# A change to a kernel

A Trainium2 kernel in Tile for eight cores. Each change is traced through the code before it is run; then its result is given, and at the end why.

## The inputs

From the reference program:

~~~python
D_MODEL = 1024
BATCH = 1
SEQ = 256
DEPTH = 1
HEAD_DIM = 64
MOBA_HEADS = D_MODEL // 128
MOBA_WIDTH = MOBA_HEADS * HEAD_DIM
DIFF_HEADS = D_MODEL // 256
DIFF_QK_WIDTH = DIFF_HEADS * 2 * HEAD_DIM
DIFF_VDIM = 2 * HEAD_DIM
DIFF_WIDTH = DIFF_HEADS * DIFF_VDIM
MIX_WIDTH = MOBA_WIDTH + DIFF_WIDTH
IN_WIDTH = 4 * MOBA_WIDTH + 2 * DIFF_QK_WIDTH + 2 * DIFF_WIDTH
MOBA_BLOCK = 256
MOBA_TOPK = 3
MOBA_QCHUNK = 32
DIFF_QBLOCK = 128
NORM_EPS = 1e-6
NEG_INF = -1e30
kernel_name = "hymba_moba_diffattn_alibi_block"
_drawn_inputs = setup_float32
def setup_float32(seed: int = 0) -> dict:
    key = jax.random.key(0)
    ks = jax.random.split(key, 13)
    f32 = jnp.float32
    nrm = lambda k, shape: jax.random.normal(k, shape, dtype=f32)
    return {
        "x": nrm(ks[0], (BATCH, SEQ, D_MODEL)),
        "norm_g": 1.0 + 0.02 * nrm(ks[1], (DEPTH, D_MODEL)),
        "w_in": nrm(ks[2], (DEPTH, D_MODEL, IN_WIDTH)) * D_MODEL ** -0.5,
        "moba_q_norm": 1.0 + 0.02 * nrm(ks[3], (DEPTH, HEAD_DIM)),
        "moba_k_norm": 1.0 + 0.02 * nrm(ks[4], (DEPTH, HEAD_DIM)),
        "diff_q_norm": 1.0 + 0.02 * nrm(ks[5], (DEPTH, HEAD_DIM)),
        "diff_k_norm": 1.0 + 0.02 * nrm(ks[6], (DEPTH, HEAD_DIM)),
        "lambda_q1": 0.1 * nrm(ks[7], (DEPTH, HEAD_DIM)),
        "lambda_k1": 0.1 * nrm(ks[8], (DEPTH, HEAD_DIM)),
        "lambda_q2": 0.1 * nrm(ks[9], (DEPTH, HEAD_DIM)),
        "lambda_k2": 0.1 * nrm(ks[10], (DEPTH, HEAD_DIM)),
        "diff_subln": 1.0 + 0.02 * nrm(ks[11], (DEPTH, DIFF_VDIM)),
        "w_out": nrm(ks[12], (DEPTH, MIX_WIDTH, D_MODEL)) * MIX_WIDTH ** -0.5,
    }
def setup_float32(seed=0):
    import zlib
    import numpy as np
    out = dict(_drawn_inputs(seed))
    spreads = {}
    factors = {'norm_g': 4.009,
     'moba_q_norm': 8.0,
     'moba_k_norm': 8.0,
     'diff_q_norm': 8.0,
     'diff_k_norm': 8.0,
     'lambda_q1': 25.992,
     'lambda_k1': 40.624,
     'lambda_q2': 21.78,
     'lambda_k2': 32.977,
     'diff_subln': 24.467}
    for name, (base, spread) in spreads.items():
        noise = np.random.default_rng([zlib.crc32(name.encode()), seed]).standard_normal(out[name].shape)
        drawn = base * np.exp(spread * noise) if base else spread * noise
        out[name] = __import__('jax').numpy.asarray(drawn.astype(out[name].dtype))
    for name, factor in factors.items():
        out[name] = (out[name] * factor).astype(out[name].dtype)
    return out
def setup_inputs():
    return {k: jnp.asarray(v).astype(jnp.bfloat16) for k, v in setup_float32(0).items()}
~~~

## The kernel

This version passes the check below.

~~~python
import numpy as np
import concourse.bass as bass
from concourse import mybir
BF = mybir.dt.bfloat16
F16 = mybir.dt.float16
F32 = mybir.dt.float32
F32R = mybir.dt.float32r
ALU = mybir.AluOpType
ACT = mybir.ActivationFunctionType
AX = mybir.AxisListType
ET = mybir.EngineType
GROUPS = [list(range(8))]
EPS = 1e-6
LAMBDA_INIT = 0.2
NEG = -1e30
WS = 16.0
def input_shard_spec():
    return {
        "w_in": (None, None, "core_a"),
        "w_out": (None, None, ("core_a", "core_b", "hbm")),
    }
def _core_table():
    rows = np.zeros((8, 128, 8), np.float32)
    for i in range(8):
        f, j = divmod(i, 4)
        if f == 0:
            s0, s1 = 2.0 ** -(2 * j + 1), 2.0 ** -(2 * j + 2)
        else:
            s0 = s1 = 2.0 ** (-2.0 * (j + 1))
        rows[i, :, 0] = f
        rows[i, :, 1] = 1 - f
        rows[i, :, 2] = s0
        rows[i, :, 3] = s1
        rows[i, :, 4] = f / 128.0
        rows[i, :, 5] = f * EPS + (1 - f)
    return rows
def kernel(tc, ins, outs):
    nc = tc.nc
    table = nc.inline_tensor(_core_table(), name="core_table")
    with (
        tc.sbuf_pool(name="sb", bufs=1) as sb,
        tc.psum_pool(name="ps", bufs=1) as ps,
        tc.manual_schedule(engines={ET.PE, ET.Activation, ET.DVE, ET.SP, ET.Pool}),
    ):
        _body(tc, nc, ins, outs, table, sb, ps)
def _body(tc, nc, ins, outs, table, sb, ps):
    x, w_in, w_out, out = ins["x"], ins["w_in"], ins["w_out"], outs[0]
    V, S, P, T = nc.vector, nc.scalar, nc.gpsimd, nc.tensor
    S.preload_act_table_set("natural_log_exp_and_others")
    x_sb = sb.tile([128, 2, 1024], BF, name="x_sb")
    for t in range(2):
        nc.sync.dma_start(out=x_sb[:, t, :], in_=x[0, t * 128:(t + 1) * 128, :])
    g8 = sb.tile([128, 8], BF, name="g8")
    nc.sync.dma_start(out=g8[:], in_=ins["norm_g"][0].rearrange("(p c) -> p c", c=8))
    lamv = sb.tile([128, 4, 64], BF, name="lamv")
    pid_a = S.partition_id()
    j_a = S.snap(pid_a % 4)
    pid_s = nc.sync.partition_id()
    j_s = nc.sync.snap(pid_s % 4)
    wv = w_in[0].rearrange("(p c) (s j e) -> p c s j e", c=8, s=4, j=4)
    wqk = sb.tile([128, 2, 8, 128], BF, name="wqk")
    wvg = sb.tile([128, 2, 8, 128], BF, name="wvg")
    def load_w(eng, j, s, dst, a=0, b=8):
        eng.dma_start(out=dst[:, a:b, :], in_=wv[:, a:b, s, bass.ds(j, 1), :].rearrange("p c o e -> p c (o e)"))
    for a in (0, 4):
        load_w(S, j_a, 1, wqk[:, 1, :, :], a, a + 4)
    for a in (0, 4):
        load_w(nc.sync, j_s, 0, wqk[:, 0, :, :], a, a + 4)
    ct = sb.tile([128, 8], F32, name="ct")
    nc.sync.dma_start(out=ct[:], in_=table[bass.ds(pid_s, 1), :, :].rearrange("o p k -> (o p) k"))
    for r, nm_ in enumerate(("lambda_q1", "lambda_k1", "lambda_q2", "lambda_k2")):
        nc.sync.dma_start(out=lamv[:, r, :], in_=ins[nm_][:, :].to_broadcast([128, 64]))
    load_w(nc.sync, j_s, 2, wvg[:, 0, :, :])
    load_w(nc.sync, j_s, 3, wvg[:, 1, :, :])
    wo = sb.tile([128, 8, 128], BF, name="wo")
    nc.sync.dma_start(out=wo[:], in_=w_out[0].rearrange("(r p) e -> p r e", p=128))
    zero = sb.tile([128, 128], BF, name="zero")
    V.memset(zero[:], 0.0)
    zwide = sb.tile([128, 512], BF, name="zwide")
    P.memset(zwide[:], 0.0)
    blk = sb.tile([128, 128], BF, name="blk")
    V.memset(blk[:], 0.0)
    V.memset(blk[0:64, 0:64], 1.0)
    V.memset(blk[64:128, 64:128], 1.0)
    one1 = sb.tile([128, 128], BF, name="one1")
    V.memset(one1[:], 1.0)
    ones = sb.tile([128, 128], BF, name="ones")
    V.memset(ones[:], 1.0)
    pid_v = V.partition_id()
    ident = sb.tile([128, 128], F16, name="ident")
    P.memset(ident[:], 1.0)
    P.affine_select(out=ident[:], in_=ident[:], pattern=[[-1, 128]], compare_op=ALU.is_equal, fill=0.0, base=0, channel_multiplier=1)
    identb = sb.tile([128, 128], BF, name="identb")
    V.tensor_copy(identb[:], ident[:])
    rows = sb.tile([5, 128], BF, name="rows")
    for r, nm_ in enumerate(("moba_q_norm", "moba_k_norm", "diff_q_norm", "diff_k_norm")):
        P.dma_start(out=rows[r:r + 1, :].rearrange("o (h d) -> o h d", h=2), in_=ins[nm_][:, :].unsqueeze(1).to_broadcast([1, 2, 64]))
    P.dma_start(out=rows[4:5, :], in_=ins["diff_subln"][:, :])
    dist = sb.tile([128, 256], F32, name="dist")
    P.iota(dist[:], pattern=[[1, 256]], base=-128, channel_multiplier=-1, allow_small_or_imprecise_dtypes=True)
    P.affine_select(out=dist[:, 128:256], in_=dist[:, 128:256], pattern=[[-1, 128]], compare_op=ALU.is_ge, fill=NEG, base=0, channel_multiplier=1)
    bias = sb.tile([128, 2, 256], BF, name="bias")
    lj = sb.tile([128, 2, 64], F32, name="lj")
    ld = sb.tile([128, 2], F32, name="ld")
    le = sb.tile([128, 2], F32, name="le")
    nl1 = sb.tile([128, 1], F32, name="nl1")
    lv = lamv[:].rearrange("p (h o) d -> p h o d", o=2)
    warm_ps = ps.tile([128, 128], F32, name="warm_ps", tag="E")
    def warm(n):
        for _ in range(n):
            T.matmul(warm_ps[:], zero[:], zero[:], start=True, stop=True)
    warm(34)
    sp = sb.tile([128, 2, 2], F32, name="sp")
    ms = sb.tile([128, 2], F32, name="ms")
    me = sb.tile([128, 2], F32, name="me")
    junk = sb.tile([128, 2, 1024], BF, name="junk")
    rstd = sb.tile([128, 2], F32, name="rstd")
    epsd = sb.tile([128, 2, 128], BF, name="epsd")
    xT = sb.tile([128, 8, 256], BF, name="xT")
    xg = sb.tile([128, 8, 256], BF, name="xg")
    xa_ps = [ps.tile([128, 4, 128], BF, name=f"xa_ps{t}", tag=f"A{t}") for t in range(2)]
    xb_ps = [ps.tile([128, 4, 128], BF, name=f"xb_ps{t}", tag=f"B{t}") for t in range(2)]
    g8f = sb.tile([128, 8], F32, name="g8f")
    g8w = sb.tile([128, 8], F32, name="g8w")
    wqkg = sb.tile([128, 2, 8, 128], F16, name="wqkg")
    TS = (slice(0, 128), slice(128, 256))
    CUT = 512
    def sumsq_act(t):
        S.activation(junk[:, t, 0:CUT], x_sb[:, t, 0:CUT], ACT.Square, accum_out=sp[:, t, 0:1])
    def sumsq_dve(t):
        V.scalar_tensor_tensor(out=junk[:, t, CUT:1024], in0=x_sb[:, t, CUT:1024], scalar=1.0, in1=x_sb[:, t, CUT:1024],
                               op0=ALU.mult, op1=ALU.mult, accum_out=sp[:, t, 1:2])
    def x_transpose(t):
        xv = x_sb[:, t, :].rearrange("p (d c) -> p c d", c=8)
        for c in range(8):
            T.transpose((xa_ps if c < 4 else xb_ps)[t][:, c % 4, :], xv[:, c, :], identb[:])
    def w_act(s, c):
        S.activation(wqkg[:, s, c, :], wqk[:, s, c, :], ACT.Copy, scale=g8w[:, c:c + 1])
    def w_dve(s, c):
        V.tensor_scalar(out=wqkg[:, s, c, :], in0=wqk[:, s, c, :], scalar1=g8w[:, c:c + 1], scalar2=None, op0=ALU.mult)
    def w_pool(s, c):
        P.tensor_scalar(out=wqkg[:, s, c, :], in0=wqk[:, s, c, :], scalar1=g8w[:, c:c + 1], scalar2=1.0, op0=ALU.mult, op1=ALU.mult)
    def xg_act(c):
        S.activation(xg[:, c, :], xT[:, c, :], ACT.Copy, scale=g8f[:, c:c + 1])
    def xg_dve(c):
        V.tensor_scalar(out=xg[:, c, :], in0=xT[:, c, :], scalar1=g8f[:, c:c + 1], scalar2=None, op0=ALU.mult)
    def xg_pool(c):
        P.tensor_scalar(out=xg[:, c, :], in0=xT[:, c, :], scalar1=g8f[:, c:c + 1], scalar2=1.0, op0=ALU.mult, op1=ALU.mult)
    x_transpose(0)
    x_transpose(1)
    sumsq_act(0)
    sumsq_dve(0)
    S.copy(xT[:, 0:4, TS[0]], xa_ps[0][:])
    V.tensor_copy(xT[:, 4:8, TS[0]], xb_ps[0][:])
    V.tensor_scalar(out=g8w[:], in0=g8[:], scalar1=WS, scalar2=None, op0=ALU.mult)
    S.copy(xT[:, 0:4, TS[1]], xa_ps[1][:])
    sumsq_dve(1)
    V.tensor_copy(xT[:, 4:8, TS[1]], xb_ps[1][:])
    sumsq_act(1)
    w_pool(1, 0)
    w_pool(1, 1)
    w_dve(1, 2)
    w_dve(1, 3)
    w_pool(1, 4)
    w_act(1, 7)
    w_dve(1, 5)
    w_dve(1, 6)
    V.tensor_tensor(out=ms[:], in0=sp[:, :, 0], in1=sp[:, :, 1], op=ALU.add)
    V.tensor_scalar(out=ms[:], in0=ms[:], scalar1=1.0 / 1024.0, scalar2=EPS, op0=ALU.mult, op1=ALU.add)
    V.tensor_scalar(out=me[:], in0=ms[:], scalar1=64.0 * EPS * WS * WS, scalar2=None, op0=ALU.mult)
    for t in range(2):
        V.tensor_scalar(out=epsd[:, t, :], in0=identb[:], scalar1=me[:, t:t + 1], scalar2=None, op0=ALU.mult)
    V.tensor_copy(g8f[:], g8[:])
    w_pool(0, 0)
    w_act(0, 1)
    w_dve(0, 2)
    w_dve(0, 3)
    small_ps = ps.tile([128, 5], F32, name="small_ps", tag="W")
    k_ps = ps.tile([128, 256], F32, name="k_ps", tag="C")
    q_ps = [ps.tile([128, 128], F32, name=f"q_ps{t}", tag=f"B{t}") for t in range(2)]
    ss_ps = ps.tile([128, 384], F32, name="ss_ps", tag="A0")
    ssq1_ps = ps.tile([128, 128], F32, name="ssq1_ps", tag="D")
    ssk, ssq = ss_ps[:, 0:256], (ss_ps[:, 256:384], ssq1_ps[:])
    KORDER = (0, 1, 2, 3, 4, 7, 5, 6)
    QORDER = (0, 1, 2, 3, 4, 5, 6, 7)
    def proj_q(t, a, b):
        for c in QORDER[a:b]:
            T.matmul(q_ps[t][:], wqkg[:, 0, c, :], xT[:, c, TS[t]], start=(c == QORDER[0]), stop=(c == QORDER[-1]))
    def add_eps(dst, src):
        T.matmul(dst, one1[:], src, start=True, stop=False)
    s_ps = [[None, None], [None, None]]
    p_sb = [sb.tile([128, 2, 128 * (t + 1)], F16, name=f"p_sb{t}") for t in range(2)]
    v_ps = ps.tile([128, 2, 128], F32, name="v_ps", tag="E")
    def score_bias(t, c):
        s_ps[t][c] = ps.tile([128, 128 * (t + 1)], F32, name=f"s_ps{t}{c}", tag=("A1", "D", "W", "A0")[2 * t + c])
        T.matmul(s_ps[t][c][:], ident[:], bias[:, c, 128 - t * 128:256], start=True, stop=False)
    def score(t, c):
        kn = 128 * (t + 1)
        T.matmul(s_ps[t][c][:], qT[c * 64:(c + 1) * 64, TS[t]], kT[c * 64:(c + 1) * 64, 0:kn], start=False, stop=True)
    XORDER = (0, 1, 5, 7, 2, 3, 4, 6)
    def proj_v(t):
        for c in XORDER:
            T.matmul(v_ps[:, t, :], xg[:, c, TS[t]], wvg[:, 0, c, :], start=(c == XORDER[0]), stop=(c == XORDER[-1]))
    cols = sb.tile([128, 5], F32, name="cols")
    gains = sb.tile([128, 4], F32, name="gains")
    gqk = sb.tile([128, 1], F32, name="gqk")
    hgain = sb.tile([128, 1], F32, name="hgain")
    sq = sb.tile([128, 2, 256], BF, name="sq")
    rs = sb.tile([128, 2, 256], F32, name="rs")
    kT = sb.tile([128, 256], F16, name="kT")
    qT = sb.tile([128, 256], F16, name="qT")
    nlam = sb.tile([128, 1], F32, name="nlam")
    inv = sb.tile([128, 1], F32, name="inv")
    al = sb.tile([128, 2], F32, name="al")
    oeps = sb.tile([128, 1], F32, name="oeps")
    identa = sb.tile([128, 2, 128], F16, name="identa")
    for c in KORDER:
        T.matmul(k_ps[:], wqkg[:, 1, c, :], xT[:, c, :], start=(c == KORDER[0]), stop=(c == KORDER[-1]))
    S.activation(sq[:, 1, :], k_ps[:], ACT.Square)
    add_eps(ssk, epsd[:])
    proj_q(0, 0, 4)
    proj_q(1, 0, 4)
    T.matmul(ssk, blk[:], sq[:, 1, :], start=False, stop=True)
    T.matmul(small_ps[:, 0:5], rows[:, :], ident[0:5, 0:5], start=True, stop=True)
    w_pool(0, 4)
    w_act(0, 5)
    w_dve(0, 6)
    w_dve(0, 7)
    proj_q(0, 4, 8)
    add_eps(ssq1_ps[:], epsd[:, 1, :])
    proj_q(1, 4, 8)
    add_eps(ssq[0], epsd[:, 0, :])
    S.activation(rs[:, 1, :], ssk, ACT.Ln, scale=1.0 / 64.0)
    S.activation(sq[:, 0, TS[0]], q_ps[0][:], ACT.Square)
    S.activation(sq[:, 0, TS[1]], q_ps[1][:], ACT.Square)
    S.activation(rs[:, 1, :], rs[:, 1, :], ACT.Exp, scale=-0.5)
    for t in range(2):
        T.matmul(ssq[t], blk[:], sq[:, 0, TS[t]], start=False, stop=True)
        S.activation(rs[:, 0, TS[t]], ssq[t], ACT.Ln)
    for t in range(2):
        S.activation(rs[:, 0, TS[t]], rs[:, 0, TS[t]], ACT.Exp, scale=-0.5)
    for c in range(2):
        P.tensor_scalar(out=bias[:, c, :], in0=dist[:], scalar1=ct[:, 2 + c:3 + c], scalar2=1.0, op0=ALU.mult, op1=ALU.mult)
    V.tensor_copy(cols[:], small_ps[:, 0:5])
    V.tensor_tensor(out=gains[:, 0:1], in0=cols[:, 0:1], in1=cols[:, 1:2], op=ALU.mult)
    V.tensor_tensor(out=gains[:, 1:2], in0=cols[:, 2:3], in1=cols[:, 3:4], op=ALU.mult)
    V.tensor_tensor(out=gains[:, 0:1], in0=gains[:, 0:1], in1=ct[:, 1:2], op=ALU.mult)
    V.scalar_tensor_tensor(out=gqk[:], in0=gains[:, 1:2], scalar=ct[:, 0:1], in1=gains[:, 0:1], op0=ALU.mult, op1=ALU.add)
    V.tensor_tensor(out=lj[:], in0=lv[:, :, 0, :], in1=lv[:, :, 1, :], op=ALU.mult)
    V.reduce_sum(ld[:], lj[:], axis=AX.X)
    xg_dve(0)
    xg_dve(1)
    for c in (2, 3, 4, 6):
        xg_pool(c)
    for t, c in ((0, 0), (1, 0), (0, 1), (1, 1)):
        score_bias(t, c)
    V.scalar_tensor_tensor(out=kT[:], in0=k_ps[:], scalar=gqk[:, 0:1], in1=rs[:, 1, :], op0=ALU.mult, op1=ALU.mult)
    for t in range(2):
        V.tensor_tensor(out=qT[:, TS[t]], in0=q_ps[t][:], in1=rs[:, 0, TS[t]], op=ALU.mult)
    for t, c in ((0, 0), (0, 1), (1, 0), (1, 1)):
        score(t, c)
    S.activation(le[:], ld[:], ACT.Exp)
    S.activation(rstd[:], ms[:], ACT.Ln)
    S.activation(rstd[:], rstd[:], ACT.Exp, scale=-0.5)
    xg_dve(5)
    xg_dve(7)
    def component_weights():
        V.tensor_scalar(out=nl1[:], in0=le[:, 1:2], scalar1=le[:, 0:1], scalar2=-LAMBDA_INIT, op0=ALU.subtract, op1=ALU.add)
        V.tensor_tensor(out=nlam[:], in0=nl1[:], in1=ct[:, 0:1], op=ALU.mult)
        V.tensor_scalar(out=inv[:], in0=nlam[:], scalar1=-1.0, scalar2=1.0, op0=ALU.mult, op1=ALU.max)
        V.tensor_tensor(out=inv[:], in0=inv[:], in1=nlam[:], op=ALU.max)
        V.reciprocal(al[:, 0:1], inv[:])
        V.scalar_tensor_tensor(out=al[:, 1:2], in0=nlam[:], scalar=al[:, 0:1], in1=ct[:, 1:2], op0=ALU.mult, op1=ALU.add)
        for c in range(2):
            P.tensor_scalar(out=identa[:, c, :], in0=ident[:], scalar1=al[:, c:c + 1], scalar2=1.0, op0=ALU.mult, op1=ALU.mult)
        P.tensor_tensor(out=oeps[:], in0=al[:, 0:1], in1=al[:, 0:1], op=ALU.mult)
        P.tensor_tensor(out=oeps[:], in0=oeps[:], in1=ct[:, 5:6], op=ALU.mult)
    def late_gains():
        V.tensor_scalar(out=gains[:, 2:3], in0=cols[:, 4:5], scalar1=ct[:, 0:1], scalar2=(1.0 - LAMBDA_INIT), op0=ALU.mult, op1=ALU.mult)
        V.tensor_tensor(out=hgain[:], in0=gains[:, 2:3], in1=ct[:, 1:2], op=ALU.add)
        V.tensor_scalar(out=ones[:], in0=ones[:], scalar1=ct[:, 4:5], scalar2=None, op0=ALU.mult)
    rd = sb.tile([128, 2, 128], F32, name="rd")
    onef = sb.tile([128, 128], F32, name="onef")
    rb_ps = ps.tile([128, 256], F32, name="rb_ps", tag="B0")
    rb = sb.tile([128, 256], F32, name="rb")
    P.memset(onef[:], 1.0)
    vs = sb.tile([128, 2, 2, 128], BF, name="vs")
    def v_copies():
        for t in range(2):
            for h in range(2):
                hs = slice(64 * h, 64 * h + 64)
                S.activation(vs[:, h, t, hs], v_ps[:, t, hs], ACT.Copy, scale=rstd[:, t:t + 1])
            for h in range(2):
                hs = slice(64 * h, 64 * h + 64)
                P.tensor_scalar(out=vs[:, 1 - h, t, hs], in0=vs[:, h, t, hs], scalar1=ct[:, 0:1], scalar2=1.0, op0=ALU.mult, op1=ALU.mult)
    nm = sb.tile([128, 2, 2], F32, name="nm")
    rsum = sb.tile([128, 2, 2], F32, name="rsum")
    dg = sb.tile([128, 2, 2, 128], F16, name="dg")
    def row_max(t, c):
        V.tensor_reduce(out=nm[:, t, c:c + 1], in_=s_ps[t][c][:], axis=AX.X, op=ALU.max, negate=True)
    def exp(t, c):
        S.activation(p_sb[t][:, c, :], s_ps[t][c][:], ACT.Exp, bias=nm[:, t, c:c + 1], accum_out=rsum[:, t, c:c + 1])
    def recip(t, c):
        V.reciprocal(rsum[:, t, c:c + 1], rsum[:, t, c:c + 1])
    def diagonal(t, c):
        V.tensor_scalar(out=dg[:, t, c, :], in0=identa[:, c, :], scalar1=rsum[:, t, c:c + 1], scalar2=None, op0=ALU.mult)
    pT0_ps = ps.tile([128, 2, 128], F32, name="pT0_ps", tag="B0")
    pT1_ps = [ps.tile([128, 2, 128], F32, name=f"pT1_ps{c}", tag=("B1", "A1")[c]) for c in range(2)]
    pT = [sb.tile([128, 2, t + 1, 128], F16, name=f"pT{t}") for t in range(2)]
    def p_transpose(t, c):
        for kb in range(t + 1):
            dst = pT0_ps[:, c, :] if t == 0 else pT1_ps[c][:, kb, :]
            T.matmul(dst, p_sb[t][:, c, kb * 128:(kb + 1) * 128], dg[:, t, c, :], start=True, stop=True)
    g_ps = ps.tile([128, 256], F32, name="g_ps", tag="C")
    warm_ps = ps.tile([128, 512], F32, name="warm1_ps", tag="B1")
    gn = sb.tile([128, 256], F32, name="gn")
    gm = sb.tile([128, 256], F32, name="gm")
    gs = sb.tile([128, 256], F32, name="gs")
    row_max(0, 0)
    exp(0, 0)
    row_max(0, 1)
    exp(0, 1)
    for t in range(2):
        V.tensor_scalar(out=rd[:, t, :], in0=identb[:], scalar1=rstd[:, t:t + 1], scalar2=None, op0=ALU.mult)
    T.matmul(rb_ps[:], onef[:], rd[:], start=True, stop=True)
    proj_v(0)
    proj_v(1)
    row_max(1, 0)
    exp(1, 0)
    row_max(1, 1)
    exp(1, 1)
    component_weights()
    V.tensor_copy(rb[:], rb_ps[:])
    late_gains()
    xr = sb.tile([128, 2, 128], BF, name="xr")
    V.tensor_copy(xr[:], x_sb[:, :, bass.ds(pid_v * 128, 128)])
    v_copies()
    for c in range(8):
        T.matmul(g_ps[:], wvg[:, 1, c, :], xg[:, c, :], start=(c == 0), stop=(c == 7))
    V.reciprocal(rsum[:, 0, :], rsum[:, 0, :])
    diagonal(0, 0)
    for _ in range(2):
        T.matmul(warm_ps[:], zero[:], zwide[:], start=True, stop=True)
    p_transpose(0, 0)
    V.tensor_tensor(out=gn[:], in0=g_ps[:], in1=rb[:], op=ALU.mult)
    P.tensor_scalar(out=gm[:], in0=gn[:], scalar1=-40.0, scalar2=1.0, op0=ALU.max, op1=ALU.mult)
    diagonal(0, 1)
    p_transpose(0, 1)
    recip(1, 0)
    recip(1, 1)
    diagonal(1, 0)
    p_transpose(1, 0)
    S.activation(gm[:], gm[:], ACT.Exp, scale=-1.0)
    S.copy(pT[0][:, :, 0, :], pT0_ps[:])
    S.activation(gm[:], gm[:], ACT.Ln, bias=1.0)
    diagonal(1, 1)
    p_transpose(1, 1)
    V.tensor_copy(pT[1][:, 0, :, :], pT1_ps[0][:])
    V.tensor_copy(pT[1][:, 1, :, :], pT1_ps[1][:])
    HALVES = (slice(0, 64), slice(64, 128))
    PIECES = [(t, r) for t in range(2) for r in HALVES]
    every = [sb.tile([128, 8, 64], BF, name=f"every{i}") for i in range(4)]
    yall = [sb.tile([128, 8, 128], BF, name=f"yall{t}") for t in range(2)]
    got = {}
    osq = sb.tile([128, 2, 128], BF, name="osq")
    og = sb.tile([128, 2, 128], F32, name="og")
    ors = sb.tile([128, 2, 128], F32, name="ors")
    mixT = [sb.tile([128, 64], BF, name=f"mixT{i}") for i in range(4)]
    y = [sb.tile([128, 128], BF, name=f"y{i}") for i in range(4)]
    oa_ps = [ps.tile([128, 128], F32, name=f"oa_ps{t}", tag=("D", "B0")[t]) for t in range(2)]
    ov_ps = [ps.tile([128, 128], F32, name=f"ov_ps{t}", tag=("W", "E")[t]) for t in range(2)]
    os_ps = [ps.tile([128, 128], F32, name=f"os_ps{t}", tag=("A0", "D")[t]) for t in range(2)]
    y_ps = [ps.tile([128, 128], F32, name=f"y_ps{i}", tag=("B1", "A1", "W", "B0")[i]) for i in range(4)]
    warm_ps = ps.tile([128, 512], F32, name="warm2_ps", tag="C")
    def values(t):
        n = 2 * (t + 1)
        for dst in (oa_ps[t], ov_ps[t]):
            for i in range(n):
                c, kb = i // (t + 1), i % (t + 1)
                T.matmul(dst[:], vs[:, c, kb, :], pT[t][:, c, kb, :], start=(i == 0), stop=(i == n - 1))
        S.activation(osq[:, t, :], oa_ps[t][:], ACT.Square)
    def sub_ln(t):
        S.activation(ors[:, t, :], os_ps[t][:], ACT.Ln, bias=oeps[:, 0:1])
    def sub_exp(t):
        S.activation(ors[:, t, :], ors[:, t, :], ACT.Exp, scale=-0.5)
    def gated(t):
        V.tensor_tensor(out=og[:, t, :], in0=ov_ps[t][:], in1=gs[:, TS[t]], op=ALU.mult)
    def mix(t):
        for i in (2 * t, 2 * t + 1):
            r = PIECES[i][1]
            V.tensor_tensor(out=mixT[i][:], in0=og[:, t, r], in1=ors[:, t, r], op=ALU.mult)
            got[i] = cc.remote_dma_broadcast_einops(every[i][:], mixT[i][:], remote_sem=cc.sems[i], repeat="R p f -> S p R f")
    with tc.collective(replica_groups=GROUPS, shared_outs=[b[:] for b in every + yall], sems=8) as cc:
        values(0)
        S.activation(gm[:], gm[:], ACT.Exp, scale=-1.0)
        T.matmul(os_ps[0][:], ones[:], osq[:, 0, :], start=True, stop=True)
        sub_ln(0)
        V.scalar_tensor_tensor(out=gs[:], in0=gn[:], scalar=hgain[:, 0:1], in1=gm[:], op0=ALU.mult, op1=ALU.mult)
        values(1)
        sub_exp(0)
        T.matmul(os_ps[1][:], ones[:], osq[:, 1, :], start=True, stop=True)
        gated(0)
        gated(1)
        mix(0)
        sub_ln(1)
        sub_exp(1)
        mix(1)
        for i, (t, r) in enumerate(PIECES):
            T.matmul(y_ps[i][r, :], ident[:, r], xr[:, t, :], start=True, stop=False)
        for _ in range(4):
            T.matmul(warm_ps[:], zero[:], zwide[:], start=True, stop=True)
        for i, (t, r) in enumerate(PIECES):
            cc.wait_inc(cc.sems[i], got[i], acquire=[every[i][:]])
            for k in range(8):
                T.matmul(y_ps[i][r, :], every[i][:, k, :], wo[:, k, :], start=False, stop=(k == 7))
            S.copy(y[i][r, :], y_ps[i][r, :])
            got[4 + i] = cc.remote_dma_broadcast_einops(yall[t][r], y[i][r, :], remote_sem=cc.sems[4 + i], repeat="R p f -> S p R f")
        for i, (t, r) in enumerate(PIECES):
            cc.wait_inc(cc.sems[4 + i], got[4 + i], acquire=[yall[t][r]])
    for t in range(2):
        for r in (slice(0, 48), slice(48, 128)):
            nc.sync.dma_start(out=out[0, t * 128 + r.start:t * 128 + r.stop, :], in_=yall[t][r].rearrange("p r e -> p (r e)"))
~~~

## The check

Each version is built for the chip and then run in the instruction-level simulator with its race detector on. The run must end, and the outputs must be finite and agree with the reference within bounds. A version can fail by a data race, a semaphore race, a deadlock, NaN or inf, wrong values, a read of memory that it has not written, or a refusal by the build. The simulator fills memory that was never written with NaN and refuses most reads of bytes that still belong to an earlier tile. Tile gives a tile its slot at its first write; tiles of one tag take their slots in the order in which the code first writes them, while other ready work may be reordered; a deadlock over slots is found when the kernel is built.

## Change 1, to the kernel above

~~~diff
--- before.py
+++ after.py
@@ -87,6 +87,8 @@
     ones = sb.tile([128, 128], BF, name="ones")
     V.memset(ones[:], 1.0)
     pid_v = V.partition_id()
+    onef = sb.tile([128, 128], F32, name="onef")
+    V.memset(onef[:], 1.0)
     ident = sb.tile([128, 128], F16, name="ident")
     P.memset(ident[:], 1.0)
     P.affine_select(out=ident[:], in_=ident[:], pattern=[[-1, 128]], compare_op=ALU.is_equal, fill=0.0, base=0, channel_multiplier=1)
@@ -109,10 +111,9 @@
     def warm(n):
         for _ in range(n):
             T.matmul(warm_ps[:], zero[:], zero[:], start=True, stop=True)
-    warm(34)
+    warm(22)
     sp = sb.tile([128, 2, 2], F32, name="sp")
     ms = sb.tile([128, 2], F32, name="ms")
-    me = sb.tile([128, 2], F32, name="me")
     junk = sb.tile([128, 2, 1024], BF, name="junk")
     rstd = sb.tile([128, 2], F32, name="rstd")
     epsd = sb.tile([128, 2, 128], BF, name="epsd")
@@ -126,9 +127,9 @@
     TS = (slice(0, 128), slice(128, 256))
     CUT = 512
     def sumsq_act(t):
-        S.activation(junk[:, t, 0:CUT], x_sb[:, t, 0:CUT], ACT.Square, accum_out=sp[:, t, 0:1])
+        S.activation(junk[:, t, 0:CUT], x_sb[:, t, 0:CUT], ACT.Square, scale=1.0 / 32.0, accum_out=sp[:, t, 0:1])
     def sumsq_dve(t):
-        V.scalar_tensor_tensor(out=junk[:, t, CUT:1024], in0=x_sb[:, t, CUT:1024], scalar=1.0, in1=x_sb[:, t, CUT:1024],
+        V.scalar_tensor_tensor(out=junk[:, t, CUT:1024], in0=x_sb[:, t, CUT:1024], scalar=1.0 / 1024.0, in1=x_sb[:, t, CUT:1024],
                                op0=ALU.mult, op1=ALU.mult, accum_out=sp[:, t, 1:2])
     def x_transpose(t):
         xv = x_sb[:, t, :].rearrange("p (d c) -> p c d", c=8)
@@ -150,13 +151,14 @@
     x_transpose(1)
     sumsq_act(0)
     sumsq_dve(0)
+    V.tensor_scalar(out=g8w[:], in0=g8[:], scalar1=WS, scalar2=None, op0=ALU.mult)
     S.copy(xT[:, 0:4, TS[0]], xa_ps[0][:])
     V.tensor_copy(xT[:, 4:8, TS[0]], xb_ps[0][:])
-    V.tensor_scalar(out=g8w[:], in0=g8[:], scalar1=WS, scalar2=None, op0=ALU.mult)
+    V.tensor_copy(g8f[:], g8[:])
+    sumsq_act(1)
+    sumsq_dve(1)
     S.copy(xT[:, 0:4, TS[1]], xa_ps[1][:])
-    sumsq_dve(1)
     V.tensor_copy(xT[:, 4:8, TS[1]], xb_ps[1][:])
-    sumsq_act(1)
     w_pool(1, 0)
     w_pool(1, 1)
     w_dve(1, 2)
@@ -164,23 +166,21 @@
     w_pool(1, 4)
     w_act(1, 7)
     w_dve(1, 5)
+    V.scalar_tensor_tensor(out=ms[:], in0=sp[:, :, 0], scalar=EPS, in1=sp[:, :, 1], op0=ALU.add, op1=ALU.add)
     w_dve(1, 6)
-    V.tensor_tensor(out=ms[:], in0=sp[:, :, 0], in1=sp[:, :, 1], op=ALU.add)
-    V.tensor_scalar(out=ms[:], in0=ms[:], scalar1=1.0 / 1024.0, scalar2=EPS, op0=ALU.mult, op1=ALU.add)
-    V.tensor_scalar(out=me[:], in0=ms[:], scalar1=64.0 * EPS * WS * WS, scalar2=None, op0=ALU.mult)
-    for t in range(2):
-        V.tensor_scalar(out=epsd[:, t, :], in0=identb[:], scalar1=me[:, t:t + 1], scalar2=None, op0=ALU.mult)
-    V.tensor_copy(g8f[:], g8[:])
+    for t in range(2):
+        V.tensor_scalar(out=epsd[:, t, :], in0=identb[:], scalar1=ms[:, t:t + 1], scalar2=64.0 * EPS * WS * WS, op0=ALU.mult, op1=ALU.mult)
+    xg_pool(2)
     w_pool(0, 0)
     w_act(0, 1)
     w_dve(0, 2)
     w_dve(0, 3)
-    small_ps = ps.tile([128, 5], F32, name="small_ps", tag="W")
+    small_ps = ps.tile([128, 5], F32, name="small_ps", tag="A1")
     k_ps = ps.tile([128, 256], F32, name="k_ps", tag="C")
     q_ps = [ps.tile([128, 128], F32, name=f"q_ps{t}", tag=f"B{t}") for t in range(2)]
-    ss_ps = ps.tile([128, 384], F32, name="ss_ps", tag="A0")
-    ssq1_ps = ps.tile([128, 128], F32, name="ssq1_ps", tag="D")
-    ssk, ssq = ss_ps[:, 0:256], (ss_ps[:, 256:384], ssq1_ps[:])
+    ssk_ps = ps.tile([128, 256], F32, name="ssk_ps", tag="A0")
+    ssq_ps = [ps.tile([128, 128], F32, name=f"ssq_ps{t}", tag="WD"[t]) for t in range(2)]
+    ssk, ssq = ssk_ps[:], (ssq_ps[0][:], ssq_ps[1][:])
     KORDER = (0, 1, 2, 3, 4, 7, 5, 6)
     QORDER = (0, 1, 2, 3, 4, 5, 6, 7)
     def proj_q(t, a, b):
@@ -218,6 +218,8 @@
         T.matmul(k_ps[:], wqkg[:, 1, c, :], xT[:, c, :], start=(c == KORDER[0]), stop=(c == KORDER[-1]))
     S.activation(sq[:, 1, :], k_ps[:], ACT.Square)
     add_eps(ssk, epsd[:])
+    for t in range(2):
+        add_eps(ssq[t], epsd[:, t, :])
     proj_q(0, 0, 4)
     proj_q(1, 0, 4)
     T.matmul(ssk, blk[:], sq[:, 1, :], start=False, stop=True)
@@ -227,13 +229,21 @@
     w_dve(0, 6)
     w_dve(0, 7)
     proj_q(0, 4, 8)
-    add_eps(ssq1_ps[:], epsd[:, 1, :])
     proj_q(1, 4, 8)
-    add_eps(ssq[0], epsd[:, 0, :])
+    V.tensor_copy(cols[:], small_ps[:, 0:5])
+    V.tensor_tensor(out=lj[:], in0=lv[:, :, 0, :], in1=lv[:, :, 1, :], op=ALU.mult)
+    V.tensor_tensor(out=gains[:, 0:1], in0=cols[:, 0:1], in1=cols[:, 1:2], op=ALU.mult)
+    V.tensor_tensor(out=gains[:, 1:2], in0=cols[:, 2:3], in1=cols[:, 3:4], op=ALU.mult)
+    V.reduce_sum(ld[:], lj[:], axis=AX.X)
+    V.tensor_tensor(out=gains[:, 0:1], in0=gains[:, 0:1], in1=ct[:, 1:2], op=ALU.mult)
+    xg_dve(0)
+    V.scalar_tensor_tensor(out=gqk[:], in0=gains[:, 1:2], scalar=ct[:, 0:1], in1=gains[:, 0:1], op0=ALU.mult, op1=ALU.add)
+    xg_dve(1)
     S.activation(rs[:, 1, :], ssk, ACT.Ln, scale=1.0 / 64.0)
     S.activation(sq[:, 0, TS[0]], q_ps[0][:], ACT.Square)
     S.activation(sq[:, 0, TS[1]], q_ps[1][:], ACT.Square)
     S.activation(rs[:, 1, :], rs[:, 1, :], ACT.Exp, scale=-0.5)
+    S.activation(le[:], ld[:], ACT.Exp)
     for t in range(2):
         T.matmul(ssq[t], blk[:], sq[:, 0, TS[t]], start=False, stop=True)
         S.activation(rs[:, 0, TS[t]], ssq[t], ACT.Ln)
@@ -241,49 +251,20 @@
         S.activation(rs[:, 0, TS[t]], rs[:, 0, TS[t]], ACT.Exp, scale=-0.5)
     for c in range(2):
         P.tensor_scalar(out=bias[:, c, :], in0=dist[:], scalar1=ct[:, 2 + c:3 + c], scalar2=1.0, op0=ALU.mult, op1=ALU.mult)
-    V.tensor_copy(cols[:], small_ps[:, 0:5])
-    V.tensor_tensor(out=gains[:, 0:1], in0=cols[:, 0:1], in1=cols[:, 1:2], op=ALU.mult)
-    V.tensor_tensor(out=gains[:, 1:2], in0=cols[:, 2:3], in1=cols[:, 3:4], op=ALU.mult)
-    V.tensor_tensor(out=gains[:, 0:1], in0=gains[:, 0:1], in1=ct[:, 1:2], op=ALU.mult)
-    V.scalar_tensor_tensor(out=gqk[:], in0=gains[:, 1:2], scalar=ct[:, 0:1], in1=gains[:, 0:1], op0=ALU.mult, op1=ALU.add)
-    V.tensor_tensor(out=lj[:], in0=lv[:, :, 0, :], in1=lv[:, :, 1, :], op=ALU.mult)
-    V.reduce_sum(ld[:], lj[:], axis=AX.X)
-    xg_dve(0)
-    xg_dve(1)
-    for c in (2, 3, 4, 6):
+    for c in (3, 4, 6):
         xg_pool(c)
-    for t, c in ((0, 0), (1, 0), (0, 1), (1, 1)):
+    for t, c in ((0, 0), (1, 1), (1, 0), (0, 1)):
         score_bias(t, c)
     V.scalar_tensor_tensor(out=kT[:], in0=k_ps[:], scalar=gqk[:, 0:1], in1=rs[:, 1, :], op0=ALU.mult, op1=ALU.mult)
     for t in range(2):
         V.tensor_tensor(out=qT[:, TS[t]], in0=q_ps[t][:], in1=rs[:, 0, TS[t]], op=ALU.mult)
     for t, c in ((0, 0), (0, 1), (1, 0), (1, 1)):
         score(t, c)
-    S.activation(le[:], ld[:], ACT.Exp)
     S.activation(rstd[:], ms[:], ACT.Ln)
     S.activation(rstd[:], rstd[:], ACT.Exp, scale=-0.5)
-    xg_dve(5)
-    xg_dve(7)
-    def component_weights():
-        V.tensor_scalar(out=nl1[:], in0=le[:, 1:2], scalar1=le[:, 0:1], scalar2=-LAMBDA_INIT, op0=ALU.subtract, op1=ALU.add)
-        V.tensor_tensor(out=nlam[:], in0=nl1[:], in1=ct[:, 0:1], op=ALU.mult)
-        V.tensor_scalar(out=inv[:], in0=nlam[:], scalar1=-1.0, scalar2=1.0, op0=ALU.mult, op1=ALU.max)
-        V.tensor_tensor(out=inv[:], in0=inv[:], in1=nlam[:], op=ALU.max)
-        V.reciprocal(al[:, 0:1], inv[:])
-        V.scalar_tensor_tensor(out=al[:, 1:2], in0=nlam[:], scalar=al[:, 0:1], in1=ct[:, 1:2], op0=ALU.mult, op1=ALU.add)
-        for c in range(2):
-            P.tensor_scalar(out=identa[:, c, :], in0=ident[:], scalar1=al[:, c:c + 1], scalar2=1.0, op0=ALU.mult, op1=ALU.mult)
-        P.tensor_tensor(out=oeps[:], in0=al[:, 0:1], in1=al[:, 0:1], op=ALU.mult)
-        P.tensor_tensor(out=oeps[:], in0=oeps[:], in1=ct[:, 5:6], op=ALU.mult)
-    def late_gains():
-        V.tensor_scalar(out=gains[:, 2:3], in0=cols[:, 4:5], scalar1=ct[:, 0:1], scalar2=(1.0 - LAMBDA_INIT), op0=ALU.mult, op1=ALU.mult)
-        V.tensor_tensor(out=hgain[:], in0=gains[:, 2:3], in1=ct[:, 1:2], op=ALU.add)
-        V.tensor_scalar(out=ones[:], in0=ones[:], scalar1=ct[:, 4:5], scalar2=None, op0=ALU.mult)
     rd = sb.tile([128, 2, 128], F32, name="rd")
-    onef = sb.tile([128, 128], F32, name="onef")
     rb_ps = ps.tile([128, 256], F32, name="rb_ps", tag="B0")
     rb = sb.tile([128, 256], F32, name="rb")
-    P.memset(onef[:], 1.0)
     vs = sb.tile([128, 2, 2, 128], BF, name="vs")
     def v_copies():
         for t in range(2):
@@ -316,22 +297,35 @@
     gn = sb.tile([128, 256], F32, name="gn")
     gm = sb.tile([128, 256], F32, name="gm")
     gs = sb.tile([128, 256], F32, name="gs")
+    V.tensor_scalar(out=nl1[:], in0=le[:, 1:2], scalar1=le[:, 0:1], scalar2=-LAMBDA_INIT, op0=ALU.subtract, op1=ALU.add)
     row_max(0, 0)
     exp(0, 0)
+    V.tensor_tensor(out=nlam[:], in0=nl1[:], in1=ct[:, 0:1], op=ALU.mult)
     row_max(0, 1)
     exp(0, 1)
+    V.tensor_scalar(out=inv[:], in0=nlam[:], scalar1=-1.0, scalar2=1.0, op0=ALU.mult, op1=ALU.max)
+    xg_dve(5)
+    V.tensor_tensor(out=inv[:], in0=inv[:], in1=nlam[:], op=ALU.max)
+    row_max(1, 0)
+    exp(1, 0)
+    V.reciprocal(al[:, 0:1], inv[:])
+    xg_dve(7)
+    V.scalar_tensor_tensor(out=al[:, 1:2], in0=nlam[:], scalar=al[:, 0:1], in1=ct[:, 1:2], op0=ALU.mult, op1=ALU.add)
+    row_max(1, 1)
+    exp(1, 1)
+    for c in range(2):
+        P.tensor_scalar(out=identa[:, c, :], in0=ident[:], scalar1=al[:, c:c + 1], scalar2=1.0, op0=ALU.mult, op1=ALU.mult)
+    P.tensor_tensor(out=oeps[:], in0=al[:, 0:1], in1=al[:, 0:1], op=ALU.mult)
+    P.tensor_tensor(out=oeps[:], in0=oeps[:], in1=ct[:, 5:6], op=ALU.mult)
     for t in range(2):
         V.tensor_scalar(out=rd[:, t, :], in0=identb[:], scalar1=rstd[:, t:t + 1], scalar2=None, op0=ALU.mult)
     T.matmul(rb_ps[:], onef[:], rd[:], start=True, stop=True)
     proj_v(0)
     proj_v(1)
-    row_max(1, 0)
-    exp(1, 0)
-    row_max(1, 1)
-    exp(1, 1)
-    component_weights()
+    V.tensor_scalar(out=gains[:, 2:3], in0=cols[:, 4:5], scalar1=ct[:, 0:1], scalar2=(1.0 - LAMBDA_INIT), op0=ALU.mult, op1=ALU.mult)
     V.tensor_copy(rb[:], rb_ps[:])
-    late_gains()
+    V.tensor_tensor(out=hgain[:], in0=gains[:, 2:3], in1=ct[:, 1:2], op=ALU.add)
+    V.tensor_scalar(out=ones[:], in0=ones[:], scalar1=ct[:, 4:5], scalar2=None, op0=ALU.mult)
     xr = sb.tile([128, 2, 128], BF, name="xr")
     V.tensor_copy(xr[:], x_sb[:, :, bass.ds(pid_v * 128, 128)])
     v_copies()
~~~

### Trace

Step 1. The hunks in order.
- Hunk 1: `onef` [128,128] F32 moves up; `V.memset` fills it.
- Hunk 2: `warm(22)` for `warm(34)` into `warm_ps` (tag E); tile `me` goes.
- Hunk 3: `sumsq_act` gains `scale=1.0 / 32.0`; `sumsq_dve` takes scalar 1/1024.
- Hunk 4: `g8w`, `g8f` and the two `sumsq(1)` calls move earlier.
- Hunk 5: `ms` becomes one instruction, `epsd` reads `ms`, `xg_pool(2)` is added, `small_ps` goes to tag A1, `ss_ps`/`ssq1_ps` become `ssk_ps` (A0) and `ssq_ps` (W, D).
- Hunk 6: `add_eps` for both `ssq` moves before `proj_q`.
- Hunk 7: `cols`, `gains`, `gqk`, `lj`, `ld`, `xg_dve(0)`, `xg_dve(1)` and `le` move up.
- Hunk 8: the old places are removed, the `score_bias` order changes, and `component_weights`, `late_gains` and the old `onef` go.
- Hunk 9: those bodies are interleaved with `row_max`, `exp`, `xg_dve(5)` and `xg_dve(7)`.

Step 2. `onef`. Its only reader is `T.matmul(rb_ps[:], onef[:], rd[:], ...)`. The name is bound once, the old definition and `P.memset(onef[:], 1.0)` both being deleted. `V.memset(onef[:], 1.0)` writes the whole tile long before. Size is unchanged and `me` is freed, so space does not grow. Twelve fewer warm matmuls write a tile that nobody reads.

Step 3. The mean square. Is the scaling the same on both halves? ScalarE computes func(scale * in + bias), as the Trainium skill's ScalarE page states, so Square gives (x/32)² = x²/1024, summed over columns 0..511. DVE gives (x·1/1024)·x over 512..1023. Then `ms = (sp0 + EPS) + sp1`, which equals the old sum/1024 + EPS. Operands `sp[:, :, 0]` and `sp[:, :, 1]` are [128,2], matching `ms`. All four columns of `sp` are written by the four sumsq calls above it. `junk` has no reader, so its bf16 rounding does not count.

Step 4. `epsd`. Old: identb times `me`, where me = ms·64·EPS·WS². New: `scalar1=ms[:, t:t + 1], scalar2=64.0 * EPS * WS * WS`, both mult. The same product, about 0.0164·ms, on the diagonal. A pointer with an immediate is the operand form already in `gains[:, 2:3]`, and the scalar is F32. Does anything still name `me`? `rstd` reads `ms`; no printed line reads `me`.

Step 5. `g8w`, `g8f`, `xg_pool(2)`. `g8w` is written before `w_pool(1, 0)`, its first user. `g8f` is written before `xg_pool(2)`, its new first reader; `xT[:, 2, :]` is filled by the two `S.copy` calls into `xT[:, 0:4, ...]`. All operands of the Pool instruction are SBUF. Coverage of `xg`: 0, 1, 5, 7 on DVE and 2, 3, 4, 6 on Pool, eight chunks once each. Chunks 5 and 7 are now after `row_max(0, 1)` and after `row_max(1, 0)`, still in front of `proj_v(0)`, whose XORDER reads them third and fourth.

Step 6. PSUM tags, each with one slot. Does any tile start before the previous tile's last access in the text?
- A1: `xa_ps[1]` last read by `S.copy(xT[:, 0:4, TS[1]], ...)`; `small_ps` written by its matmul, read by `V.tensor_copy(cols...)`; then `s_ps[0][0]`, last read by `exp(0, 0)`; then `pT1_ps[1]`; then `y_ps[1]`.
- A0: `xa_ps[0]`, `ssk_ps` (last read the Ln with 1/64), `s_ps[1][1]` (last read `exp(1, 1)`), `os_ps[0]`.
- W: `ssq_ps[0]`, last read by its Ln, then `s_ps[1][0]`, `ov_ps[0]`, `y_ps[2]`.
- D: `ssq_ps[1]`, its Ln, `s_ps[0][1]`, `oa_ps[0]`, `os_ps[1]`.
- B0: `xb_ps[0]`, `q_ps[0]` (last read by `qT`), `rb_ps` (read by `V.tensor_copy(rb...)`), `pT0_ps`, then `oa_ps[1]`, then `y_ps[3]`.

The crucial case is A1: had the `cols` copy stayed in its old place it would still precede `score_bias(0, 0)`; moved up, it does so by more. Tags are A0, A1, B0, B1, C, D, E, W: eight banks, the full count.

Step 7. Accumulation groups. The PSUM page says a `first_mm` clears a whole bank's bits in the quadrants written, so an open group in a shared bank would be harmed. Now ssk opens in A0, ssq[0] in W and ssq[1] in D. Between `add_eps(ssq[t])` and `T.matmul(ssq[t], blk...)` the PE runs `proj_q` (B0, B1), `ssk` (A0) and `small_ps` (A1); no `start=True` falls into W or D. `score_bias` into W and D comes later, after the Ln reads. Results: one1ᵀ·diag(me) gives me[n] on every row; the blk matmul adds the sums. Each dst is 128 wide and its rhs `epsd[:, t, :]` is 128 wide; ssk is 256 against [2,128].

Step 8. Circular waits, with engines in written order. PE reaches `small_ps` after `ssk`, which needs `sq[:, 1, :]` from an ACT instruction written earlier. DVE's `cols` copy waits for that matmul. ACT's `le` waits for `ld`, behind `cols` on DVE. PE's later ssq matmuls wait for ACT Squares written before `le`. Could `w_dve(0, 6)` and `w_dve(0, 7)`, which `proj_q(0, 4, 8)` needs, stand behind the `cols` copy? They are written before it. Every edge points backwards in the text, slot releases included by Step 6, so no cycle is available.

Step 9. The new `score_bias` order (0,0), (1,1), (1,0), (0,1) opens banks A1, A0, W, D. Bias columns are taken by t and c, so order changes no value. The `score` matmuls find each bank opened by its own `start=True`.

Step 10. Inlined weights. Order on DVE: `nl1` (reads `le`), `nlam`, `inv` twice, `al[:, 0:1]`, `al[:, 1:2]`, then Pool `identa` and `oeps`. Each reads only names written above it, formulas unchanged. `diagonal(0, 0)` uses `identa` later; `hgain` precedes `gs`, and `ones` is scaled before `os_ps`. The skill's VectorE page warns that same-engine reads after writes need a semaphore, as in `inv` to `al`; Tile emits those from tile accesses, and all of these are plain tile operands. `rd` reads `rstd`, whose ACT instructions are written before any exp.

Step 11. Weighing. No fault was met. The riskiest new access is `small_ps` in A1, the bank that `s_ps[0][0]` takes next; `V.tensor_copy(cols[:], small_ps[:, 0:5])`, written before `score_bias(0, 0)`, closes it. The forecast is that the version builds, runs to the end and agrees with the reference.

Verdict before the run: it passes the check (chance of passing: 95 in 100).

### Result

The version passed the check.

## Why change 1 passed

A near version read memory that it had not written, or went out of bounds:

~~~text
concourse.bass_interp.WorkerFailure: Worker process crashed during simulation: 1 (exit code 1), 2 (exit code 1), 3 (exit code 1), 4 (exit code 1), 5 (exit code 1), 6 (exit code 1), 7 (exit code 1), 8 (exit code 1)
Worker 1 raised RuntimeError: Attempt to read data for sbuf tensor ld_163 (id: 25) accessed memory that's uninitialized
(The other workers' errors are in this exception's `raised`, and on stderr.)
~~~

From that version to this one:

~~~diff
--- before.py
+++ after.py
@@ -231,16 +231,4 @@
     proj_q(0, 4, 8)
     proj_q(1, 4, 8)
-    S.activation(rs[:, 1, :], ssk, ACT.Ln, scale=1.0 / 64.0)
-    S.activation(sq[:, 0, TS[0]], q_ps[0][:], ACT.Square)
-    S.activation(sq[:, 0, TS[1]], q_ps[1][:], ACT.Square)
-    S.activation(rs[:, 1, :], rs[:, 1, :], ACT.Exp, scale=-0.5)
-    S.activation(le[:], ld[:], ACT.Exp)
-    for t in range(2):
-        T.matmul(ssq[t], blk[:], sq[:, 0, TS[t]], start=False, stop=True)
-        S.activation(rs[:, 0, TS[t]], ssq[t], ACT.Ln)
-    for t in range(2):
-        S.activation(rs[:, 0, TS[t]], rs[:, 0, TS[t]], ACT.Exp, scale=-0.5)
-    for c in range(2):
-        P.tensor_scalar(out=bias[:, c, :], in0=dist[:], scalar1=ct[:, 2 + c:3 + c], scalar2=1.0, op0=ALU.mult, op1=ALU.mult)
     V.tensor_copy(cols[:], small_ps[:, 0:5])
     V.tensor_tensor(out=lj[:], in0=lv[:, :, 0, :], in1=lv[:, :, 1, :], op=ALU.mult)
@@ -252,4 +240,16 @@
     V.scalar_tensor_tensor(out=gqk[:], in0=gains[:, 1:2], scalar=ct[:, 0:1], in1=gains[:, 0:1], op0=ALU.mult, op1=ALU.add)
     xg_dve(1)
+    S.activation(rs[:, 1, :], ssk, ACT.Ln, scale=1.0 / 64.0)
+    S.activation(sq[:, 0, TS[0]], q_ps[0][:], ACT.Square)
+    S.activation(sq[:, 0, TS[1]], q_ps[1][:], ACT.Square)
+    S.activation(rs[:, 1, :], rs[:, 1, :], ACT.Exp, scale=-0.5)
+    S.activation(le[:], ld[:], ACT.Exp)
+    for t in range(2):
+        T.matmul(ssq[t], blk[:], sq[:, 0, TS[t]], start=False, stop=True)
+        S.activation(rs[:, 0, TS[t]], ssq[t], ACT.Ln)
+    for t in range(2):
+        S.activation(rs[:, 0, TS[t]], rs[:, 0, TS[t]], ACT.Exp, scale=-0.5)
+    for c in range(2):
+        P.tensor_scalar(out=bias[:, c, :], in0=dist[:], scalar1=ct[:, 2 + c:3 + c], scalar2=1.0, op0=ALU.mult, op1=ALU.mult)
     for c in (3, 4, 6):
         xg_pool(c)
~~~

The place that could most easily have broken is the move of `S.activation(le[:], ld[:], ACT.Exp)`. It leaves its spot after the `score` calls and goes in among the ScalarE work on `rs`, so its input has to move up as well.

In this version `V.tensor_tensor(out=lj[:], ...)` and `V.reduce_sum(ld[:], lj[:], axis=AX.X)` stand above it. Tile tracks read-after-write from the accesses as they are traced, so it makes ScalarE wait for the VectorE reduction.

The near version had the same instructions in another order: the whole ScalarE run, `le` included, stood above the `cols`/`lj`/`ld` block. When `le` was traced, `ld` had no writer. Tile had nothing to wait on, and the later `reduce_sum` could only be ordered after that read. The message names the tile: "sbuf tensor ld_163 ... accessed memory that's uninitialized". It prints this error for worker 1 and reports that all eight workers crashed.

The differing lines move only that ScalarE run, with its `ssq` matmuls and `bias` instructions, below the `gqk` and `xg_dve(1)` lines. The kernel before the change was protected in the same way, since `reduce_sum` stood above the late `le`.

The rule comes from Tile's access tracking in traced order and from the simulator's message on uninitialized reads.

On a chip. No chip run of this version is shown, and a pass in the simulator leaves that open.

The trace in hindsight. The forecast was right. Step 8 decided it for the real risk: "ACT's `le` waits for `ld`, behind `cols` on DVE", followed by every edge pointing backwards in the text. It asked this as a question about cycles, though; whether `ld` is written before its moved read was not tested as a step of its own. Step 11 ranked `small_ps` in A1 as riskiest; its closing line holds, but the near version broke on `ld`. Recounts agree: nine hunks, 34 − 22 = 12 warm matmuls, 64·1e-6·256 ≈ 0.0164, eight PSUM tags. The pass settles, for the simulator, the new bank assignment and the scaled sums of squares. No step rested on left-out lines.

To carry over. When a read is moved earlier onto another engine's run under Tile, find the line that writes its tile and check that it still stands above the read in the text, because a writer traced later gives the read nothing to wait for.
